# Two-layer token mixer with a top-k gated product-key expert feed-forward

A Trainium2 kernel in raw Bass, and a series of changes to it. Each change is traced through the code, then its result is given.

The kernel runs `LAYERS` = 2 layers over 256 tokens, each streaming weight tiles through a ring of `RING` = 4 raw slots: sync loads a tile, the scalar engine rounds its high part, the vector engine makes the low part, and the tensor engine multiplies the high and low parts into PSUM. After the mixing and query tiles, 128 "up" tiles fill the activations, which gates then scale before 128 "down" tiles accumulate the output. The gates reach the activations by two routes: indirect accumulating DMAs on the gpsimd queue add them into DRAM tables that are fetched back through `wt` and `wt2`, and for the remaining token sets `hots` builds one-hot operands that `scatter` multiplies into `gp` and `weigh` applies. Counting semaphores order all of it: `low_ready` and `product` for the tile ring, `hot1_ready`, `scattered` and `weighted` for the sets, and `landed`, `wt_in` and `weighed` for the tables.

## The inputs

The reference program's inputs, by name, type and shape:

~~~text
x: float32 [1, 256, 1024]
c: float32 [1, 1024]
norm1_g: float32 [2, 1024]
norm2_g: float32 [2, 1024]
w_mod: float32 [2, 1024, 6144]
b_mod: float32 [2, 6144]
conv_w_in: float32 [1, 1024, 3072]
conv_w: float32 [1, 3, 1024]
conv_w_out: float32 [1, 1024, 1024]
pool_w_in: float32 [1, 1024, 1024]
pool_w_grp: float32 [1, 4, 256, 256]
pool_scale: float32 [1, 1024]
pool_w_out: float32 [1, 1024, 1024]
peer_w_q: float32 [2, 1024, 2048]
peer_k1: float32 [2, 128, 128]
peer_k2: float32 [2, 128, 128]
peer_u: float32 [2, 16384, 1024]
peer_v: float32 [2, 16384, 1024]
final_g: float32 [1024]
~~~

## The kernel

This version passes the check below. Parts that the changes do not touch are left out, as marked.

~~~python
from contextlib import ExitStack
import concourse.bass as bass
from concourse import mybir
F32 = mybir.dt.float32
F32R = mybir.dt.float32r
BF16 = mybir.dt.bfloat16
U32 = mybir.dt.uint32
ALU = mybir.AluOpType
ACT = mybir.ActivationFunctionType
AX_X = mybir.AxisListType.X
P = 128
D = 1024
DC = D // P
T = 256
TC = T // P
LAYERS = 2
NEXT = 5
MODS = 6
HEADS = 8
KEYS = 128
TOPK = 16
HALF = KEYS // 2
EPS = 1e-6
RING = 4
AHEAD = 3
WINDOWS = (16, 8, 4, 2)
PAD = max(WINDOWS)
TAPS = 3
SET = 8
SETS = P // SET
PAIRS = SET // 2
LATE_T = 64
LATE_UP = 108
LATE_SETS = LATE_T // SET
LAYER_SETS = 2 * SETS - LATE_SETS
WAYS = 4
LATE_S = LATE_T * WAYS // P
LATE_K = TOPK // WAYS
LATE_GROUPS = HALF // 2
TURN = 76
FIRST_SET = 80
BANKS = 4
FOLDS = BANKS + KEYS - FIRST_SET
PARTS = 3
CHUNK = 1024
CHUNKS = KEYS * P // CHUNK
WRING = 4
WTILES = 2
GROUPS = KEYS // WTILES
LOWEST = -3.0e38
C_C, C_N1, C_N2 = 0, 8, 24
C_BM = 40
C_CW = C_BM + LAYERS * MODS * DC
C_PS = C_CW + TAPS * DC
C_FG = C_PS + DC
C_IOTA = C_FG + DC
C_EYE = C_IOTA + P
C_CNT = C_EYE + P
SMALL = C_CNT + len(WINDOWS) * PAD
HEAD = [(1, 0, 1), (1, 1, 1), (1, 2, 2), (1, 4, 2), (1, 6, 2), (0, 0, 2), (0, 2, 2), (0, 4, 2), (0, 6, 1), (0, 7, 1)]
STREAM = [[("conv_in", 24), ("conv_out", 8), ("query", 16), ("up", KEYS), ("down", KEYS)],
# ... lines 62 to 70 left out
    def __init__(self, eng, sem):
        self.eng, self.sem, self.n = eng, sem, 0
    def did(self, ins):
        ins.then_inc(self.sem, 1)
        self.n += 1
        return self.n
    def need(self, value):
        self.eng.wait_ge(self.sem, value)
    def link(self, ins):
        self.need(self.did(ins))
def program(nc, small, x_in, k_t, w_mod, conv_in, conv_out, query, up, down, pool_in, pool_group, pool_out,
            x_spill, out):
    AT, TILES = places()
# ... lines 84 to 88 left out
    with ExitStack() as ctx:
        def sb(name, shape, dt):
            return ctx.enter_context(nc.sbuf_tensor(name, shape, dt))
        def sem(name):
            return ctx.enter_context(nc.semaphore(name))
        A = sb("acts", [P, KEYS * T], F32)
# ... lines 95 to 116 left out
        table = [nc.dram_tensor(f"table{n}", (P * KEYS * P, 1), F32, kind="Internal").ap() for n in range(LAYERS)]
        rows = [v.rearrange("(p n) one -> p (n one)", p=P) for v in table]
        table2 = [nc.dram_tensor(f"late{n}", (P * KEYS * LATE_T, 1), F32, kind="Internal").ap() for n in range(LAYERS)]
        rows2 = [v.rearrange("(p n) one -> p (n one)", p=P) for v in table2]
        shelf = [nc.dram_tensor(f"shelf{n}", (LATE_S, P, 2 * P // WAYS), F32, kind="Internal").ap() for n in range(LAYERS)]
        wt2 = [mov_l[:, RING + n, 0:WTILES * LATE_T].bitcast(F32) for n in range(WRING)]
        hot1 = sb("hot1", [P, 2, PAIRS, PARTS, HALF, 2], BF16)
        hot2 = sb("hot2", [P, 2, PAIRS, P, 2], BF16)
        gate_rest = hot2[:].rearrange("p a b c d -> p (a b c d)").bitcast(F32)[:, 0:P]
        LN = P // WAYS
        spare = [gate[:, 0:LATE_T // 2].rearrange("p h n two -> p (h n two)").bitcast(F32)[:, 0:2 * LN],
                 idx1[:, 0:LATE_T].bitcast(F32), idx2[:, 0:LATE_T].bitcast(F32)]
        LATE_AT = [spare[0][:, 0:LN].bitcast(U32), spare[1].bitcast(U32)]
        LATE_GATE = [spare[0][:, LN:2 * LN], spare[2]]
        iota = sm[:, C_IOTA:C_IOTA + KEYS].bitcast(BF16).rearrange("p (n two) -> p n two", two=2)
        eye = sm[:, C_EYE:C_EYE + P]
        def part(a, n):
            return A[:, a:a + n]
        X = part(0, DC * T).rearrange("p (c t) -> p c t", c=DC)
        mtile = part(2048, 2 * D).rearrange("p (s n) -> p s n", s=2)
        ntile = part(10240, NEXT * D).rearrange("p (s n) -> p s n", s=NEXT)
        macc = part(4096, MODS * D).rearrange("p (m n) -> p m n", m=MODS)
        keys = part(15360, 2 * P).rearrange("p (s n) -> p s n", s=2)
# ... lines 140 to 152 left out
        Z = part(B0 + 2560, DC * T).rearrange("p (c t) -> p c t", c=DC)
        UP = part(B0 + 4864, DC * (PAD + T)).rearrange("p (c t) -> p c t", c=DC)
        W1 = part(B0 + 7168, 2 * (PAD + T)).rearrange("p (c t) -> p c t", c=2)
        W2 = part(B0 + 7936, 2 * (PAD + T)).rearrange("p (c t) -> p c t", c=2)
        WS = part(B0 + 8704, 2 * PAD).rearrange("p (c t) -> p c t", c=2)
        ROWS = TC * HEADS
        E = part(B0, TC * D).rearrange("p (tc n) -> p tc n", tc=TC)
        B1 = TURN * T
        Q = part(B1, 2 * HEADS * T).rearrange("p (n t) -> p n t", n=2 * HEADS)
        S = part(B1 + 4096, ROWS * 2 * KEYS)
        EQ = part(B1 + 8192, 2 * 2 * TOPK * TOPK)
        o = B1 + 9216
        SC = part(o, T)
        FL = part(o + 256, T).bitcast(U32)
        IDX = part(o + 512, 2 * T).bitcast(U32)
        LPLACE = part(o, P)
        PACK = part(o + 256, 2 * P).rearrange("p (q a n) -> p q a n", q=WAYS, a=2)
        AB = part(o + 1024, 4 * TOPK).bitcast(U32)
        EX = part(o + 1088, 2 * T)
        GT1 = part(o + 1600, P)
        PLACE = part(o + 1600 + P, TOPK)
        SUM = part(o + 1856, ROWS)
        RS = part(o + 1872, ROWS)
# ... lines 176 to 182 left out
        def psum(name, n):
            return ctx.enter_context(nc.psum_tensor(name, [P, n, 512], F32))
# ... lines 185 to 240 left out
        GROUP = range(AT[1, "pool_group"], AT[1, "pool_group"] + 4)
        def tile_row(s):
            return raw[:, s]
        def taken_of(n, v):
            return v[:, 0:D // 2] if isinstance(n, int) and n in GROUP else v
        def flat(t):
            return t[:].rearrange("p a b -> p (a b)")
        def side(m):
            return acc[:, m % 4] if m % 4 < 2 else ps[:, m % 4 - 2]
        def turned_back(c):
            b = (ps, acc)[c // 4]
            return b[:, c % 4 // 2, (c % 2) * T:(c % 2 + 1) * T]
        block = ctx.enter_context(nc.Block())
        @block.sync
        def _(sp):
            sp.sem_inc(mtile_used, 2)
            sp.sem_inc(next_used, NEXT)
            sp.dma_start(sm[:], small).then_inc(small_in, 16)
            def load(layer, name, j, s):
                n0 = AT[layer, name]
                static = isinstance(j, int)
                if not static or n0 + j >= RING:
                    sp.wait_ge(low_ready, j + (n0 - RING + 1))
                src = tiles_of[name, layer]
                src = src[j] if static else src[bass.ds(j, 1)].rearrange("a p n -> (a p) n")
                sp.dma_start(tile_row(s), src).then_inc(raw_full[s], 16)
            def load_mod(layer, m, k, t, slot):
                sp.wait_ge(mtile_used, t + 1)
                sp.dma_start(mtile[:, slot], w_mod[layer, k * P:(k + 1) * P, m * D:(m + 1) * D]
                             ).then_inc(mtile_in[slot], 16)
# ... lines 271 to 281 left out
            for t in range(1, 32):
# ... lines 283 to 289 left out
                if t in shift2:
# ... lines 291 to 294 left out
                    sp.dma_start(mhead[:, 1, n], w_mod[0, n * P:(n + 1) * P, 3 * D:4 * D]
                                 ).then_inc(shift2_in[n % 2], 16)
            def run(layer, name, tiles, first=0):
                with sp.Fori(0, tiles // RING) as i:
                    for s in range(RING):
                        load(layer, name, i * RING + (first + s), s)
            def clear(layer, at):
                cols = bass.ds(at, CHUNK) if not isinstance(at, int) else slice(at, at + CHUNK)
                sp.dma_start(rows[layer][:, cols], nothing).then_inc(zeroed[layer], 16)
            def clear_late(layer, n):
                at = HALF * LATE_T + n * CHUNK
                sp.dma_start(rows2[layer][:, at:at + CHUNK], nothing).then_inc(zeroed2[layer], 16)
            sp.wait_ge(const_ready, 5)
            for layer in range(LAYERS):
# ... lines 309 to 326 left out
                if layer == 0:
                    for j in range(8):
                        load(0, "up", j, j % RING)
                        clear(0, (8 + j) * CHUNK)
                    with sp.Fori(0, CHUNKS // 2) as i:
                        for s in range(RING):
                            load(0, "up", i * RING + (8 + s), s)
                            if s % 2:
                                clear(1, i * (2 * CHUNK) + s // 2 * CHUNK)
                    done = 8 + CHUNKS // 2 * RING
                    for n in range(LAYERS * LATE_T * HALF // CHUNK):
                        load(0, "up", done + n, n % RING)
                        clear_late(n % LAYERS, n // LAYERS)
                    done += LAYERS * LATE_T * HALF // CHUNK
                else:
                    done = 0
                run(layer, "up", LATE_UP - done, done)
                sp.wait_ge(shelved, 16 * LATE_S * (layer + 1))
                sp.wait_ge(hot1_ready, layer * LAYER_SETS + LATE_SETS)
                sp.dma_start(spare[0], shelf[layer][0]).then_inc(fetched, 16)
                for n in (1, 2):
                    sp.dma_start(spare[n], shelf[layer][1][:, (n - 1) * LN:n * LN]).then_inc(fetched, 16)
                run(layer, "up", KEYS - LATE_UP, LATE_UP)
                def fetch(i, s, free):
                    if free is not None:
                        sp.wait_ge(weighed, free)
                    n = WTILES * P
                    at = i * (WRING * n) + s * n
                    cols = bass.ds(at, n) if not isinstance(at, int) else slice(at, at + n)
                    sp.dma_start(wt[s], rows[layer][:, cols]).then_inc(wt_in[s], 16)
                for j in range(2 * RING):
                    load(layer, "down", j, j % RING)
                    if j < WRING:
                        if j == 0:
                            sp.wait_ge(landed, 16 * TOPK * HEADS * (layer + 1))
                        elif j == 1:
                            sp.wait_ge(product, AT[layer, "down"] + RING)
                        fetch(0, j, layer * GROUPS - WRING + j + 1 if layer else None)
                with sp.Fori(0, (HALF - 2 * RING) // RING) as i:
                    for s in range(RING):
                        load(layer, "down", i * RING + (2 * RING + s), s)
                        fetch(i + 1, s, i * WRING + (layer * GROUPS + s + 1))
                for q in range(RING):
                    load(layer, "down", HALF + q, q)
                    fetch(GROUPS // WRING - 1, q, (layer + 1) * GROUPS - 2 * WRING + q + 1)
                sp.wait_ge(wl_ready, (2 * layer + 1) * HALF)
                sp.wait_ge(spilled, 16 * (layer + 1))
                sp.dma_start(A[:, 0:DC * T], x_spill).then_inc(reloaded, 16)
                if layer == 1:
                    run(1, "down", HALF - RING, HALF + RING)
                else:
                    sp.dma_start(keys, k_t[1]).then_inc(keys_in, 16)
                    for j in range(HALF):
                        if j >= RING:
# ... lines 381 to 393 left out
        def _(pool):
            nc.gpsimd.memset(ones[:], 1.0).then_inc(const_ready, 1)
            nc.gpsimd.memset(eps[:], EPS).then_inc(const_ready, 1)
            nc.gpsimd.memset(zeros[:], 0.0).then_inc(const_ready, 1)
            nc.gpsimd.memset(macc[:, 2:MODS].rearrange("p m n -> p (m n)"), 0.0).then_inc(const_ready, 1)
            nc.gpsimd.memset(nothing, 0.0).then_inc(const_ready, 1)
            def add_gates(layer, p):
                pool.wait_ge(picked, layer * HEADS + p + 1)
                if layer or p:
                    pool.wait_ge(landed, 16 * TOPK * (layer * HEADS + p))
                for k in range(TOPK):
                    col = p * TOPK + k
                    nc.gpsimd.indirect_dma_start(
                        table[layer], bass.IndirectOffsetOnAxis(ap=DEST[:, col:col + 1], axis=0),
                        GT0[:, col:col + 1], None,
                        compute_op=ALU.add).then_inc(landed, 16)
            def add_late(layer, n, k):
                h, m = n // LATE_S, n % LATE_S
                if k == 0 and (layer or h):
                    pool.wait_ge(late_in[m], 16 * LATE_K * (layer * HEADS + h))
                col = h * LATE_K + k
                nc.gpsimd.indirect_dma_start(
                    table2[layer], bass.IndirectOffsetOnAxis(ap=LATE_AT[m][:, col:col + 1], axis=0),
                    LATE_GATE[m][:, col:col + 1], None,
                    compute_op=ALU.add).then_inc(late_in[m], 16)
            def fetch_late(layer, i, s, free):
                if free is not None:
                    pool.wait_ge(weighed2, free)
                n = WTILES * LATE_T
                at = i * (WRING * n) + (HALF * LATE_T + s * n)
                cols = bass.ds(at, n) if not isinstance(at, int) else slice(at, at + n)
                nc.gpsimd.dma_start(wt2[s], rows2[layer][:, cols]).then_inc(wt2_in[s], 16)
            for layer in range(LAYERS):
                pool.wait_ge(zeroed[layer], 16 * CHUNKS)
                for p in range(HEADS):
                    add_gates(layer, p)
                pool.wait_ge(landed, 16 * TOPK * HEADS * (layer + 1))
                pool.wait_ge(zeroed2[layer], 16 * (LATE_T * HALF // CHUNK))
                pool.wait_ge(fetched, 16 * 3 * (layer + 1))
                for n in range(LATE_S * HEADS):
                    for k in range(LATE_K):
                        add_late(layer, n, k)
                pool.wait_ge(product, AT[layer, "down"] + RING)
                for n in range(LATE_S):
                    pool.wait_ge(late_in[n], 16 * LATE_K * HEADS * (layer + 1))
                for s in range(WRING):
                    fetch_late(layer, 0, s, layer * LATE_GROUPS - WRING + s + 1 if layer else None)
                with pool.Fori(0, LATE_GROUPS // WRING - 1) as i:
                    for s in range(WRING):
                        fetch_late(layer, i + 1, s, i * WRING + (layer * LATE_GROUPS + s + 1))
        @block.scalar
        def _(act):
            act.sem_inc(evac_act, 2)
            act.sem_inc(evac_dve, 2)
            def round_tile(n, s):
                act.wait_ge(product, n + 1)
                nc.scalar.activation(taken_of(n, flat(high[s])), taken_of(n, tile_row(s)), ACT.Copy
                                     ).then_inc(high_ready, 1)
            def arrived(k, s):
                act.wait_ge(raw_full[s], k * 16)
            def ahead(i, n0, s):
                t = s + AHEAD
                arrived(i + (n0 // RING + t // RING + 1), t % RING)
                round_tile(i * RING + (n0 + t), t % RING)
            def second_half(i, n, bank_, to):
                act.wait_ge(product, i * RING + (n + 1 + RING))
                nc.scalar.activation(to, bank_[:, T:2 * T], ACT.Copy).then_inc(half_out, 1)
            def load_table(func):
                warm_count[0] += 1
                nc.scalar.activation(warm[:], eps[:], func).then_inc(warmed, 1)
                act.wait_ge(warmed, warm_count[0])
            warm_count = [0]
            def square(c):
                nc.scalar.activation(sq[:, c], X[:, c], ACT.Square).then_inc(sq_done, 1)
# ... lines 468 to 489 left out
            def flat2(v):
                return v.rearrange("p c t -> p (c t)")
            def split_z(free, ready):
                for c in range(DC):
                    act.wait_ge(*free(c))
                    act.wait_ge(*ready(c))
                    nc.scalar.activation(mov_h[:, c], Z[:, c], ACT.Copy).then_inc(mh_done, 1)
            def only_round(n0, tiles):
                with act.Fori(0, tiles // RING) as i:
                    for s in range(RING):
                        ahead(i, n0, s)
            def conv_in_rounds(n0):
                for t in range(3 * DC - 1):
                    ahead(t // RING, n0, t % RING)
                    if t % 3 == 0:
                        act.wait_ge(evac_dve, 2 + t)
                        act.wait_ge(product, n0 + t + 1 + RING)
                        nc.scalar.activation(cs[:, t // 3 % 2], ps[:, t % 2, 0:T], ACT.Copy).then_inc(evac_dve, 1)
                split_z(lambda c: (freed, c + 1), lambda c: (evac_dve, 2 + 3 * (c + 1)))
# ... lines 509 to 521 left out
            for layer in range(LAYERS):
# ... lines 523 to 527 left out
                else:
                    n0 = AT[1, "pool_in"]
                    for j in range(8):
                        ahead(j // RING, n0, j % RING)
                        act.wait_ge(product, n0 + j + 1 + RING)
                        nc.scalar.activation(UP[:, j, PAD:PAD + T], ps[:, j % 2, 0:T], ACT.Copy).then_inc(evac_dve, 1)
                    split_z(lambda c: (product, AT[1, "pool_group"] + RING), lambda c: (z_ready, c + 1))
                    n0 = AT[1, "pool_group"]
                    for j in range(4):
                        ahead(0, n0, j)
                        act.wait_ge(product, n0 + j + 1 + RING)
                        for c in range(2 * j, 2 * j + 2):
                            nc.scalar.activation(mov_h[:, c], side(j)[:, (c % 2) * T:(c % 2 + 1) * T], ACT.Copy,
# ... lines 541 to 545 left out
                for s in range(RING):
                    ahead(0, n0, s)
                    if s < 2:
                        act.wait_ge(product, n0 + s + 1 + RING)
                        nc.scalar.activation(A[:, B1 + s * T:B1 + (s + 1) * T], ps[:, s, 0:T], ACT.Copy
                                             ).then_inc(evac_act, 1)
# ... lines 552 to 561 left out
                def gelu(i, first, s):
                    ahead(i, n0 + first, s)
                    act.wait_ge(product, i * RING + (n0 + first + s + 1 + RING))
                    nc.scalar.activation(A[:, bass.ds(i * (RING * T) + (first + s) * T, T)],
                                         ps[:, s % 2, 0:T], ACT.Gelu).then_inc(evac_act, 1)
                def gelus(first, trips):
                    with act.Fori(0, trips) as i:
                        for s in range(RING):
                            gelu(i, first, s)
# ... lines 571 to 578 left out
                for j in range(8, FIRST_SET):
                    if j in exps:
                        p = exps[j]
                        act.wait_ge(soft_in, HEADS * layer + p + 1)
                        sc = SC[:, TC * p * TOPK:TC * (p + 1) * TOPK]
                        nc.scalar.activation(sc, sc, ACT.Exp).then_inc(soft_exp, 1)
# ... lines 585 to 588 left out
                def place(i, s):
                    return A[:, bass.ds(i * (RING * T) + (FIRST_SET + s) * T, T)]
                def gelu_sum(i, s):
                    act.wait_ge(folded, i * RING + (k0 + s + 1))
                    nc.scalar.activation(place(i, s), place(i, s), ACT.Gelu).then_inc(evac_act, 1)
                for s in range(RING):
# ... lines 595 to 607 left out
                def last_gelu(j):
                    act.wait_ge(folded, k0 + j - FIRST_SET + 1)
                    h = A[:, j * T:(j + 1) * T]
                    nc.scalar.activation(h, h, ACT.Gelu).then_inc(evac_act, 1)
                def weight(g, s, group, late=None):
                    act.wait_ge(weighed, group + (layer * GROUPS + 1))
                    if late is not None:
                        act.wait_ge(weighed2, late + (layer * LATE_GROUPS + 1))
                    nc.scalar.activation(mov_h[:, s], A[:, bass.ds(g * T, T)] if not isinstance(g, int)
                                         else A[:, g * T:(g + 1) * T], ACT.Copy).then_inc(wh_ready, 1)
                for j in range(KEYS - RING, KEYS):
                    if j == KEYS - 1:
                        last_gelu(j - RING)
                        act.wait_ge(weighted, layer * LAYER_SETS + SETS)
                        for s in range(2):
                            act.wait_ge(block_left, layer * RING + s + 1)
# ... lines 624 to 655 left out
                def evac(b):
                    act.wait_ge(acc_done, 3 * layer + b + 1)
                    nc.scalar.activation(E[:, b % 2, (b // 2) * 512:(b // 2 + 1) * 512], acc[:, b, :], ACT.Copy
                                         ).then_inc(acc_out_act, 1)
                def squares(c0):
                    for c in range(c0, c0 + DC // 2):
                        act.wait_ge(x_ready, layer * DC + c + 1)
                        square(c)
# ... lines 664 to 674 left out
        def _(dve):
            steps = Steps(dve, step)
            did, need, link = steps.did, steps.need, steps.link
            def turn(v, n):
                return v.rearrange("p (r n) -> p r n", n=n)
# ... lines 680 to 685 left out
            def slot(n):
                rest_of(n + AHEAD)
# ... lines 688 to 698 left out
            def add_mod(m, tile, k, first):
                c = cact[:, k:k + 1]
                if first:
                    return nc.vector.tensor_scalar(macc[:, m], tile, c, None, ALU.mult)
                return nc.vector.scalar_tensor_tensor(macc[:, m], tile, c, macc[:, m], ALU.mult, ALU.add)
# ... lines 704 to 726 left out
            def quarters(m):
                nc.vector.tensor_reduce(msum[:, m], macc[:, m].rearrange("p (j i) -> p j i", i=32), AX_X, ALU.add,
                                        apply_transpose=True).then_inc(quarters_done, 1)
# ... lines 730 to 755 left out
                def scaled(c):
                    dst = xr[:, c] if k < 4 else A[:, B0 + c * T:B0 + (c + 1) * T]
                    nc.vector.scalar_tensor_tensor(dst, X[:, c], weight[:, c:c + 1], gp[:, 0, T:2 * T], ALU.mult,
                                                   ALU.mult).then_inc(xr_done, 1)
# ... lines 760 to 786 left out
            def bank(n0, j):
                slot(n0 + j)
                dve.wait_ge(product, n0 + j + 1 + RING)
                return ps[:, j % 2, 0:T]
            def use_mtile(m, k, t, slot_):
                dve.wait_ge(mtile_in[slot_], t)
                add_mod(m, mtile[:, slot_], k, False).then_inc(mtile_used, 1)
# ... lines 794 to 830 left out
                def beside():
                    slot(n0 + tile[0])
                    tile[0] += 1
                def four(p):
                    return [(r, side, S[:, (2 * p + r) * 2 * KEYS + side * KEYS:][:, 0:KEYS])
                            for r in range(2) for side in range(2)]
                def index(p, r, side):
                    a = ((2 * p + r) * 2 + side) * TOPK
                    return IDX[:, a:a + TOPK]
                def best(p, r):
                    a = (2 * p + r) * TOPK
                    return SC[:, a:a + TOPK], FL[:, a:a + TOPK]
# ... lines 843 to 988 left out
                def ways(v):
                    return v[t].rearrange("p (h q k) -> p h q k", h=HEADS, q=WAYS)
                def to(a):
                    return PACK[t, :, a].rearrange("p q (h k) -> p h q k", h=HEADS)
# ... lines 993 to 999 left out
            def hots(half, k):
                u = k % 2
                def over(v, n):
                    v = v[:, k * SET:(k + 1) * SET].rearrange("p (h two) -> p h two", two=2)
                    return v.unsqueeze(2).broadcast_to([P, PAIRS, n, 2])
                def number(a, b):
                    return iota[:, a:b].unsqueeze(1).broadcast_to([P, PAIRS, b - a, 2])
# ... lines 1007 to 1012 left out
                nc.vector.tensor_tensor(
                    hot1[:, u].rearrange("p h n e two -> p (h n) e two"),
                    eq.unsqueeze(2).broadcast_to([P, PAIRS, PARTS, HALF, 2]).rearrange("p h n e two -> p h n (e two)"),
                    parts.unsqueeze(2).broadcast_to([P, PAIRS * PARTS, HALF, 2]), ALU.mult).then_inc(hot1_ready, 1)
            def weigh(layer, half, k):
                u = k % 2
                dve.wait_ge(scattered, layer * LAYER_SETS + half * (SETS - LATE_SETS) + k + 1)
                a = A[:, half * B0:half * B0 + HALF * T].rearrange("p (g t) -> p g t", t=T)
                a = a[:, :, P + k * SET:P + (k + 1) * SET]
                g = gp[:, u, :].rearrange("p (t g) -> p g t", t=SET)
                nc.vector.tensor_tensor(a, a, g, ALU.mult).then_inc(weighted, 1)
            def weigh_first(layer, q):
                dve.wait_ge(wt_in[q % WRING], 16 * (layer * (GROUPS // WRING) + q // WRING + 1))
                a = A[:, WTILES * q * T:WTILES * (q + 1) * T].rearrange("p (g t) -> p g t", t=T)[:, :, 0:P]
                nc.vector.tensor_tensor(a, a, wt[q % WRING].rearrange("p (g t) -> p g t", t=P),
                                        ALU.mult).then_inc(weighed, 1)
            def weigh_late(layer, q):
                dve.wait_ge(wt2_in[q % WRING], 16 * (layer * (LATE_GROUPS // WRING) + q // WRING + 1))
                g0 = HALF + WTILES * q
                a = A[:, g0 * T:(g0 + WTILES) * T].rearrange("p (g t) -> p g t", t=T)[:, :, P:P + LATE_T]
                nc.vector.tensor_tensor(a, a, wt2[q % WRING].rearrange("p (g t) -> p g t", t=LATE_T),
                                        ALU.mult).then_inc(weighed2, 1)
            halves = [0]
            def fold(bank_, at):
                halves[0] += 1
                dve.wait_ge(half_out, halves[0])
                return nc.vector.tensor_tensor(A[:, at:at + T], bank_[:, 0:T], A[:, at:at + T], ALU.add)
            def two_sets(half, k):
                for n in range(2):
                    weigh(layer, half, k + n)
                for n in range(2, 4):
                    if k + n < SETS:
                        hots(half, k + n)
            for layer in range(LAYERS):
                if layer == 0:
# ... lines 1048 to 1050 left out
                    for j in range(DC):
# ... lines 1052 to 1055 left out
                        if j < DC - 1:
                            slot(n0 + 3 * j + 1)
                        dve.wait_ge(product, n0 + 3 * j + 2 + RING)
                        p = ps[:, (3 * j + 1) % 2, 0:T]
                        dve.wait_ge(evac_dve, 2 + 3 * j + 1)
# ... lines 1061 to 1069 left out
                        else:
                            split_z(0, 4)
                        dve.wait_ge(product, n0 + 3 * j + 3 + RING)
                        need(three)
                        nc.vector.tensor_tensor(Z[:, j], ps[:, (3 * j + 2) % 2, 0:T], cv[:, 2],
# ... lines 1075 to 1148 left out
                def low_weight(g):
                    if g < KEYS:
                        s = g % RING
                        dve.wait_ge(wh_ready, g + (layer * KEYS + 1))
                        nc.vector.tensor_tensor(mov_l[:, s], A[:, g * T:(g + 1) * T], mov_h[:, s].bitcast(F32),
                                                ALU.subtract).then_inc(wl_ready, 1)
# ... lines 1155 to 1161 left out
                for j in range(FIRST_SET, KEYS):
# ... lines 1163 to 1166 left out
                    if j == FIRST_SET + 16:
                        dve.wait_ge(shelved, 16 * LATE_S * (layer + 1))
                    slot(n0 + j)
                    fold(side(j - FIRST_SET), j * T).then_inc(folded, 1)
# ... lines 1171 to 1180 left out
                weigh_first(layer, 1)
                low_weight(2)
                hots(1, LATE_SETS)
                hots(1, LATE_SETS + 1)
                dve.wait_ge(evac_act, 2 + (layer + 1) * (16 + KEYS))
                for j in range(HALF):
                    slot(n0 + j)
                    if j + AHEAD < HALF:
                        low_weight(j + AHEAD)
                    if j < 7:
                        if j % 2 == 0:
                            weigh_first(layer, j // 2 + 2)
                    else:
                        weigh_first(layer, j - 1)
                    if j % 8 == (2 if j >= 8 else 3) and j // 8 * 2 < SETS - LATE_SETS:
                        two_sets(1, j // 8 * 2 + LATE_SETS)
                    if j >= HALF - 3:
                        weigh_late(layer, j - (HALF - 3))
                for g in range(AHEAD):
                    low_weight(HALF + g)
                for j in range(HALF - AHEAD):
                    slot(n0 + HALF + j)
# ... lines 1203 to 1221 left out
                def evac(b):
                    nc.vector.tensor_copy(E[:, b % 2, (b // 2) * 512:(b // 2 + 1) * 512], acc[:, b, :]
                                          ).then_inc(acc_out_dve, 1)
# ... lines 1225 to 1237 left out
                for c in range(1, DC // 2):
# ... lines 1239 to 1241 left out
                    nc.vector.tensor_tensor(total, sq[:, 0] if c == 1 else total, sq[:, c],
                                            ALU.add).then_inc(half_done, 1)
                dve.wait_ge(product, n0 + KEYS + RING)
                evac(3)
                add_to_x(DC // 2)
# ... lines 1247 to 1250 left out
        def _(pe):
# ... lines 1252 to 1265 left out
            def add_quarters(m0, m1):
                pe.wait_ge(mod_taken, 4 * sums[0])
                sums[0] += 1
                quartered[0] += m1 - m0
                pe.wait_ge(quarters_done, quartered[0])
                n = D // 32
                nc.tensor.matmul(gp[:, 1, m0 * n:m1 * n], same32[:],
                                 msum[:, m0:m1].rearrange("p m n -> p (m n)"),
                                 start=True, stop=True).then_inc(msum_done, 1)
            def keep_warm(n):
                for _ in range(n):
                    nc.tensor.matmul(acc[:, 3, 0:P], zeros[:], zeros[:], start=True, stop=True)
# ... lines 1278 to 1283 left out
            def square_sums(k, c0, c1):
                for c in range(c0, c1):
                    pe.wait_ge(sq_done, DC * k + c + 1)
                    token_sums(sq[:, c], c == 0, c == DC - 1)
            def total_sums(k):
                pe.wait_ge(total_done, (k // 2 + 1) * (DC - 2))
                token_sums(total, True, False)
                square_sums(k, DC - 1, DC)
# ... lines 1292 to 1298 left out
            def moving(c):
                pe.wait_ge(ml_done, moved[0] * DC + c + 1)
            def first_two(layer, name, evac, evac0):
                late = name == "conv_in"
                pe.wait_ge(low_ready, AT[layer, name] + (1 if late else 2))
                pe.wait_ge(evac, evac0 + 2)
                def one(s, w, m, c, first, last):
                    return nc.tensor.matmul(ps[:, s, 0:T], w[s][:, c], m[:, c], start=first, stop=last)
# ... lines 1307 to 1312 left out
                if late:
                    pe.wait_ge(low_ready, AT[layer, name] + 2)
                    for c in range(DC):
                        one(1, low, mov_h, c, False, False)
                lag = DC // 2
                for c in range(DC + lag):
                    if c < DC:
                        moving(c)
                        ins = one(0, high, mov_l, c, False, c == DC - 1)
                        if c == DC - 1:
                            ins.then_inc(product, 1)
                    if c >= lag:
                        ins = one(1, high, mov_l, c - lag, False, c - lag == DC - 1)
                ins.then_inc(product, 1)
            def three(dst, s, c, mv, first, last, skip=False):
                for n, (w, m) in enumerate(((high, mov_h), (high, mov_l), (low, mov_h))):
# ... lines 1329 to 1348 left out
            def project(layer, name, i, s, evac, evac0, last=False):
                pe.wait_ge(low_ready, i * RING + (AT[layer, name] + s + 1))
                pe.wait_ge(evac, i * RING + (evac0 + s + 1))
                for c in range(0 if name == "query" else DC):
# ... lines 1353 to 1362 left out
                else:
                    ins.then_inc(product, 1)
            def run(layer, name, tiles, evac, evac0, behind_norm=False):
                if behind_norm:
                    first_two(layer, name, evac, evac0)
                for s in range(2 if behind_norm else 0, RING):
                    project(layer, name, 0, s, evac, evac0)
                n = tiles // RING - 2
                if n:
                    with pe.Fori(0, n) as i:
                        for s in range(RING):
                            project(layer, name, i, RING + s, evac, evac0)
                for s in range(tiles - RING, tiles):
                    project(layer, name, 0, s, evac, evac0, name == "conv_in" and s == tiles - 1)
                if name != "query":
                    moved[0] += 1
            for layer in range(LAYERS):
# ... lines 1380 to 1401 left out
                else:
                    pe.wait_ge(evac_act, 2 + out_act)
                    run(1, "pool_in", 8, evac_dve, 32, True)
                    for s in range(RING):
                        pe.wait_ge(low_ready, AT[1, "pool_group"] + s + 1)
                        if s == 2:
                            pe.wait_ge(evac_dve, 2 + 32 + 8)
                        for oc in range(2):
                            for kc in range(2):
                                pe.wait_ge(ml_done, moved[0] * DC + 2 * s + kc + 1)
                                ins = three(side(s)[:, oc * T:(oc + 1) * T], s, 2 * oc + kc, 2 * s + kc,
                                            kc == 0, kc == 1)
                        ins.then_inc(product, 1)
                    moved[0] += 1
                    run(1, "pool_out", 8, evac_dve, 44)
# ... lines 1417 to 1422 left out
                def up_tile(i, first, s, per=RING):
                    pe.wait_ge(low_ready, i * per + (n0 + first + s + 1))
                    pe.wait_ge(evac_act, i * per + (out_act + 16 + first + s + 1))
                    for c in range(DC):
                        ins = three(ps[:, s % 2, 0:T], s % RING, c, c, c == 0, c == DC - 1)
                    ins.then_inc(product, 1)
                def scores(n):
                    if n == 0:
# ... lines 1431 to 1433 left out
                        pe.wait_ge(mod_taken, 4 * sums[0])
                    else:
                        pe.wait_ge(score_out, 8 * layer + n - 1)
                    for q in range(4):
                        tc, hs = q // 2, 2 * n + q % 2
                        ins = nc.tensor.matmul(gp[:, n % 2, q * P:(q + 1) * P], Q[:, hs, tc * P:(tc + 1) * P],
                                               keys[:, hs % 2], start=True, stop=True)
                    ins.then_inc(score_done, 1)
                def scatter(half, i, k, per=0):
                    k0 = layer * LAYER_SETS + half * SETS
                    u = k % 2
                    pe.wait_ge(hot1_ready, i * per + (k0 + k + 1))
                    for j in range(SET):
                        for n in range(PARTS):
                            ins = nc.tensor.matmul(gp[:, u, j * HALF:(j + 1) * HALF], hot2[:, u, j // 2, :, j % 2],
                                                   hot1[:, u, j // 2, n, :, j % 2], start=(n == 0),
                                                   stop=(n == PARTS - 1))
                    ins.then_inc(scattered, 1)
                for n in range(8):
# ... lines 1453 to 1468 left out
                def late_tile(i, s, freeing=False):
                    pe.wait_ge(low_ready, i * 12 + (n0 + FIRST_SET + s + 1))
                    pe.wait_ge(folded, i * 12 + (layer * FOLDS + s + 1))
                    side_by_side(side(s), s % RING, freeing).then_inc(product, 1)
                    if s % 6 == 3:
                        scatter(0, i, s // 6 * 2, 4)
# ... lines 1475 to 1485 left out
                for half in range(2):
                    def down_banks(s, banks, closing, opening=False):
                        for b in banks:
                            tok = slice(b % 2 * P, (b % 2 + 1) * P)
                            cols = slice(b // 2 * 512, (b // 2 + 1) * 512)
                            for n, (v, w) in enumerate(((high, mov_h), (low, mov_h), (high, mov_l))):
                                ins = nc.tensor.matmul(acc[:, b, :], w[:, s, tok], flat(v[s])[:, cols],
                                                       start=(opening and n == 0),
                                                       stop=(closing and n == 2), skip_group_check=True)
                            if closing and b < 3:
                                ins.then_inc(acc_done, 1)
                        return ins
                    def arrived(i, s, per=RING):
                        pe.wait_ge(low_ready, i * per + (n0 + half * HALF + s + 1))
                        pe.wait_ge(wl_ready, i * per + (layer * KEYS + half * HALF + s + 1))
                    def down_tile(i, s, per=RING, opening=False):
                        arrived(i, s, per)
                        down_banks(s % RING, range(4), False, opening).then_inc(product, 1)
                    if half == 0:
                        for s in range(8):
                            down_tile(0, s, 8, s == 0)
                            if s == 2:
                                scatter(1, 0, 0, 2)
                                scatter(1, 0, 1, 2)
                        late = (SETS - LATE_SETS) // 2
                        with pe.Fori(0, late - 1) as i:
                            for s in range(8):
                                down_tile(i, 8 + s, 8)
                                if s == 1:
                                    scatter(1, i, 2, 2)
                                    scatter(1, i, 3, 2)
                        with pe.Fori(0, HALF // 8 - late) as i:
                            for s in range(8):
                                down_tile(i, 8 * late + s, 8)
                    else:
                        with pe.Fori(0, HALF // RING - 2) as i:
                            for s in range(RING):
                                down_tile(i, s)
                        for s in range(RING):
                            down_tile(HALF // RING - 2, s)
                        for s in range(RING):
                            arrived(HALF // RING - 1, s)
                            down_banks(s, (0, 1), s == RING - 1)
                def turn_back(c0):
                    pe.wait_ge(acc_out_act, 2 * layer + c0 // 4 + 1)
                    pe.wait_ge(acc_out_dve, 2 * layer + c0 // 4 + 1)
                    for c in range(c0, c0 + DC // 2):
                        for tc in range(TC):
                            ins = nc.tensor.transpose(turned_back(c)[:, tc * P:(tc + 1) * P],
                                                      E[:, tc, c * P:(c + 1) * P], eye)
                        if c % 2:
                            ins.then_inc(back, 1)
                for s in range(RING):
                    down_banks(s, (2, 3), s == RING - 1).then_inc(product, 1)
                    if s == 0:
                        if layer == 0:
                            pe.wait_ge(weighted, LAYER_SETS)
                            add_quarters(0, NEXT)
                        turn_back(0)
                pe.wait_ge(half_done, (layer + 1) * (DC // 2 - 1))
                token_sums(total, True, False)
                turn_back(DC // 2)
                square_sums(2 * layer + 2, DC // 2, DC)
                keep_warm(12)
            spread(4)
def kernel(**inputs):
# ... lines 1552 to 1555 left out
    def chunks(v):
        v = v.reshape(-1, DC, P)
        return v.transpose(2, 0, 1).reshape(P, -1)
    def tiles(w):
        k, n = w.shape
        return w.reshape(k // P, P, n // P, P).transpose(2, 1, 0, 3).reshape(n // P, P, k)
# ... lines 1562 to 1589 left out
    for name, v in arrays.items():
        arrays[name] = v = np.ascontiguousarray(v)
        args.append(nc.dram_tensor(name, v.shape, mybir.dt.from_np(v.dtype), kind="ExternalInput").ap())
    x_spill = nc.dram_tensor("x_spill", (P, DC * T), F32, kind="Internal").ap()
    out = nc.dram_tensor("out", (P, DC * T), F32, kind="ExternalOutput").ap()
# ... lines 1595 to 1599 left out
~~~

## The check

Each version is built for the chip and then run in the instruction-level simulator with its race detector on. The run must end, and the outputs must be finite and agree with the reference within bounds. A version can fail by a data race (a PSUM bank conflict among them), a semaphore race, a deadlock, NaN or inf, wrong values, a read of memory that it has not written, or a refusal by the build. The simulator fills memory that was never written with NaN and refuses most reads of bytes that still belong to an earlier tile.

## Change 1, to the kernel above

~~~diff
--- before.py
+++ after.py
@@ -29,11 +29,11 @@
 SET = 8
 SETS = P // SET
 PAIRS = SET // 2
-LATE_T = 64
-LATE_UP = 108
+LATE_T = 80
+LATE_UP = 112
 LATE_SETS = LATE_T // SET
 LAYER_SETS = 2 * SETS - LATE_SETS
-WAYS = 4
+WAYS = 8
 LATE_S = LATE_T * WAYS // P
 LATE_K = TOPK // WAYS
 LATE_GROUPS = HALF // 2
@@ -124,10 +124,11 @@
         hot2 = sb("hot2", [P, 2, PAIRS, P, 2], BF16)
         gate_rest = hot2[:].rearrange("p a b c d -> p (a b c d)").bitcast(F32)[:, 0:P]
         LN = P // WAYS
-        spare = [gate[:, 0:LATE_T // 2].rearrange("p h n two -> p (h n two)").bitcast(F32)[:, 0:2 * LN],
-                 idx1[:, 0:LATE_T].bitcast(F32), idx2[:, 0:LATE_T].bitcast(F32)]
-        LATE_AT = [spare[0][:, 0:LN].bitcast(U32), spare[1].bitcast(U32)]
-        LATE_GATE = [spare[0][:, LN:2 * LN], spare[2]]
+        old = gate[:, 0:LATE_T // 2].rearrange("p h n two -> p (h n two)").bitcast(F32)
+        spare = [old[:, n * 2 * LN:(n + 1) * 2 * LN] for n in range(LATE_S - 2)]
+        spare += [v[:, 0:LATE_T].bitcast(F32)[:, 0:2 * LN] for v in (idx1, idx2)]
+        LATE_AT = [v[:, 0:LN].bitcast(U32) for v in spare]
+        LATE_GATE = [v[:, LN:2 * LN] for v in spare]
         iota = sm[:, C_IOTA:C_IOTA + KEYS].bitcast(BF16).rearrange("p (n two) -> p n two", two=2)
         eye = sm[:, C_EYE:C_EYE + P]
         def part(a, n):
@@ -334,18 +335,18 @@
                             if s % 2:
                                 clear(1, i * (2 * CHUNK) + s // 2 * CHUNK)
                     done = 8 + CHUNKS // 2 * RING
-                    for n in range(LAYERS * LATE_T * HALF // CHUNK):
+                    for n in range(3 * RING):
                         load(0, "up", done + n, n % RING)
-                        clear_late(n % LAYERS, n // LAYERS)
-                    done += LAYERS * LATE_T * HALF // CHUNK
+                        if n < LAYERS * LATE_T * HALF // CHUNK:
+                            clear_late(n % LAYERS, n // LAYERS)
+                    done += 3 * RING
                 else:
                     done = 0
                 run(layer, "up", LATE_UP - done, done)
                 sp.wait_ge(shelved, 16 * LATE_S * (layer + 1))
                 sp.wait_ge(hot1_ready, layer * LAYER_SETS + LATE_SETS)
-                sp.dma_start(spare[0], shelf[layer][0]).then_inc(fetched, 16)
-                for n in (1, 2):
-                    sp.dma_start(spare[n], shelf[layer][1][:, (n - 1) * LN:n * LN]).then_inc(fetched, 16)
+                for n in range(LATE_S):
+                    sp.dma_start(spare[n], shelf[layer][n]).then_inc(fetched, 16)
                 run(layer, "up", KEYS - LATE_UP, LATE_UP)
                 def fetch(i, s, free):
                     if free is not None:
@@ -356,12 +357,12 @@
                     sp.dma_start(wt[s], rows[layer][:, cols]).then_inc(wt_in[s], 16)
                 for j in range(2 * RING):
                     load(layer, "down", j, j % RING)
-                    if j < WRING:
-                        if j == 0:
-                            sp.wait_ge(landed, 16 * TOPK * HEADS * (layer + 1))
-                        elif j == 1:
-                            sp.wait_ge(product, AT[layer, "down"] + RING)
-                        fetch(0, j, layer * GROUPS - WRING + j + 1 if layer else None)
+                    if j == 0:
+                        sp.wait_ge(landed, 16 * TOPK * HEADS * (layer + 1))
+                    elif j == RING - 1:
+                        sp.wait_ge(product, AT[layer, "down"] + RING)
+                    for q in ({0: (0,), RING - 1: (1, 2, 3)}.get(j, ())):
+                        fetch(0, q, layer * GROUPS - WRING + q + 1 if layer else None)
                 with sp.Fori(0, (HALF - 2 * RING) // RING) as i:
                     for s in range(RING):
                         load(layer, "down", i * RING + (2 * RING + s), s)
@@ -429,7 +430,7 @@
                     add_gates(layer, p)
                 pool.wait_ge(landed, 16 * TOPK * HEADS * (layer + 1))
                 pool.wait_ge(zeroed2[layer], 16 * (LATE_T * HALF // CHUNK))
-                pool.wait_ge(fetched, 16 * 3 * (layer + 1))
+                pool.wait_ge(fetched, 16 * LATE_S * (layer + 1))
                 for n in range(LATE_S * HEADS):
                     for k in range(LATE_K):
                         add_late(layer, n, k)
@@ -1440,7 +1441,7 @@
                                                keys[:, hs % 2], start=True, stop=True)
                     ins.then_inc(score_done, 1)
                 def scatter(half, i, k, per=0):
-                    k0 = layer * LAYER_SETS + half * SETS
+                    k0 = (2 * layer + half) * SETS
                     u = k % 2
                     pe.wait_ge(hot1_ready, i * per + (k0 + k + 1))
                     for j in range(SET):
@@ -1507,16 +1508,12 @@
                             if s == 2:
                                 scatter(1, 0, 0, 2)
                                 scatter(1, 0, 1, 2)
-                        late = (SETS - LATE_SETS) // 2
-                        with pe.Fori(0, late - 1) as i:
+                        with pe.Fori(0, HALF // 8 - 1) as i:
                             for s in range(8):
                                 down_tile(i, 8 + s, 8)
                                 if s == 1:
                                     scatter(1, i, 2, 2)
                                     scatter(1, i, 3, 2)
-                        with pe.Fori(0, HALF // 8 - late) as i:
-                            for s in range(8):
-                                down_tile(i, 8 * late + s, 8)
                     else:
                         with pe.Fori(0, HALF // RING - 2) as i:
                             for s in range(RING):
@@ -1539,7 +1536,7 @@
                     down_banks(s, (2, 3), s == RING - 1).then_inc(product, 1)
                     if s == 0:
                         if layer == 0:
-                            pe.wait_ge(weighted, LAYER_SETS)
+                            pe.wait_ge(weighted, 2 * SETS)
                             add_quarters(0, NEXT)
                         turn_back(0)
                 pe.wait_ge(half_done, (layer + 1) * (DC // 2 - 1))
~~~

The change raises `LATE_T`, `LATE_UP` and `WAYS`, re-cuts `spare`, regroups the first `wt` fetches, and rewrites the counts of `scatter` in terms of `SETS` and its loop in terms of `HALF`. Two things are to be checked: whether the slices of `spare` lie in bytes of `gate`, `idx1` and `idx2` no longer read, and whether the counts awaited on `hot1_ready` and `weighted` are reached by `hots` and `weigh`.

With `WAYS = 8`, `LATE_S` is 5 and `LN` is 16, so each `spare` slice has 32 F32 columns. Their bytes describe tokens 128 to 191, which are sets 0 to 7. The second half starts at `hots(1, LATE_SETS)`, set 10, and sync writes the slices behind a `hot1_ready` wait for ten sets. This place holds.

In the second half `hots` builds sets 10 and 11, then `two_sets` adds 12 to 15; `k + n < SETS` bars more. With the first half's 16, layer 0 raises `hot1_ready` to 22. `scatter` has `k0` = 16 there: the calls at `s == 2` ask for 17 and 18, and trip i asks for 2i + 19 and 2i + 20. Trip 2 asks for 23.

The next `hots` is in layer 1, behind `dve.wait_ge(product, n0 + KEYS + RING)`, which needs all 128 down tiles. The tensor engine stands behind down tile 25, so neither side moves. `weighted` also stops at 22, short of 32, but that wait lies after the first half's tiles.

Verdict: it deadlocks.

Result: the version deadlocked.

~~~text
DeadlockException: Deadlock detected!
simulate(): machine quiescent with 53 timeline(s) still parked — deadlock:
  core 0 I-12071: parked on DeviceAcquire { device: Engine { engine: PE, component: WAIT_STAGE }, role: OTHER, parts: DeviceParts { mask: 65535, mode: 0 } }
  core 0 I-12071: parked on SemWait { wait: SyncWait { sync_type: semaphore, id: 194, ant_name: Some("hot1_ready"), wait_mode: sem_ge_reg, wait_value: None, wait_reg: Some("PE_tmp_12068") }, receive_overhead_ns: 29 }
  core 0 I-12072: parked on DeviceAcquire { device: Engine { engine: PE, component: WAIT_STAGE }, role: OTHER, parts: DeviceParts { mask: 65535, mode: 0 } }
  core 0 I-12073: parked on DeviceAcquire { device: Engine { engine: PE, component: WAIT_STAGE }, role: OTHER, parts: DeviceParts { mask: 65535, mode: 0 } }
[cut]
~~~

## Change 2, to the kernel above

~~~diff
--- before.py
+++ after.py
@@ -1440,7 +1440,7 @@
                                                keys[:, hs % 2], start=True, stop=True)
                     ins.then_inc(score_done, 1)
                 def scatter(half, i, k, per=0):
-                    k0 = layer * LAYER_SETS + half * SETS
+                    k0 = (2 * layer + half) * SETS
                     u = k % 2
                     pe.wait_ge(hot1_ready, i * per + (k0 + k + 1))
                     for j in range(SET):
@@ -1507,16 +1507,12 @@
                             if s == 2:
                                 scatter(1, 0, 0, 2)
                                 scatter(1, 0, 1, 2)
-                        late = (SETS - LATE_SETS) // 2
-                        with pe.Fori(0, late - 1) as i:
+                        with pe.Fori(0, HALF // 8 - 1) as i:
                             for s in range(8):
                                 down_tile(i, 8 + s, 8)
                                 if s == 1:
                                     scatter(1, i, 2, 2)
                                     scatter(1, i, 3, 2)
-                        with pe.Fori(0, HALF // 8 - late) as i:
-                            for s in range(8):
-                                down_tile(i, 8 * late + s, 8)
                     else:
                         with pe.Fori(0, HALF // RING - 2) as i:
                             for s in range(RING):
@@ -1539,7 +1535,7 @@
                     down_banks(s, (2, 3), s == RING - 1).then_inc(product, 1)
                     if s == 0:
                         if layer == 0:
-                            pe.wait_ge(weighted, LAYER_SETS)
+                            pe.wait_ge(weighted, 2 * SETS)
                             add_quarters(0, NEXT)
                         turn_back(0)
                 pe.wait_ge(half_done, (layer + 1) * (DC // 2 - 1))
~~~

The change makes `scatter` count from `(2 * layer + half) * SETS`, runs it in every trip of a single down-tile loop, and makes the layer-0 wait on `weighted` ask for `2 * SETS`. Two things are to be checked: whether `hots` raises `hot1_ready` to every count that `scatter` awaits, and whether `weigh` raises `weighted` to `2 * SETS` before that wait.

`LATE_SETS` is 8. In the second half the vector engine calls `hots(1, LATE_SETS)` and `hots(1, LATE_SETS + 1)`, and `two_sets` adds sets 10 to 15 at j = 3, 10 and 18; at j = 26 the test `k + n < SETS` bars sets 16 and 17. Those 8 increments follow the first half's 16, so layer 0 leaves `hot1_ready` at 24. On the tensor engine `k0` is 16: the calls at `s == 2` ask for 17 and 18, and trip i of the loop asks for 2i + 19 and 2i + 20. Trip 3 asks for 25.

The next `hots` belongs to layer 1, which the vector engine enters only past `dve.wait_ge(product, n0 + KEYS + RING)`. That count needs all 128 down tiles, and the tensor engine is held behind down tile 33. Each waits for the other.

`weigh` runs 16 + 8 = 24 times in layer 0, short of the 32 in `pe.wait_ge(weighted, 2 * SETS)`. That wait comes after the first half's tiles, so the first circle closes before it.

Verdict: it deadlocks.

Result: the version deadlocked.

~~~text
DeadlockException: Deadlock detected!
simulate(): machine quiescent with 53 timeline(s) still parked — deadlock:
  core 0 I-11928: parked on DeviceAcquire { device: Engine { engine: PE, component: WAIT_STAGE }, role: OTHER, parts: DeviceParts { mask: 65535, mode: 0 } }
  core 0 I-11928: parked on SemWait { wait: SyncWait { sync_type: semaphore, id: 191, ant_name: Some("hot1_ready"), wait_mode: sem_ge_reg, wait_value: None, wait_reg: Some("PE_tmp_11925") }, receive_overhead_ns: 29 }
  core 0 I-11929: parked on DeviceAcquire { device: Engine { engine: PE, component: WAIT_STAGE }, role: OTHER, parts: DeviceParts { mask: 65535, mode: 0 } }
  core 0 I-11930: parked on DeviceAcquire { device: Engine { engine: PE, component: WAIT_STAGE }, role: OTHER, parts: DeviceParts { mask: 65535, mode: 0 } }
[cut]
~~~

## Change 3, to the kernel above

~~~diff
--- before.py
+++ after.py
@@ -356,12 +356,12 @@
                     sp.dma_start(wt[s], rows[layer][:, cols]).then_inc(wt_in[s], 16)
                 for j in range(2 * RING):
                     load(layer, "down", j, j % RING)
-                    if j < WRING:
-                        if j == 0:
-                            sp.wait_ge(landed, 16 * TOPK * HEADS * (layer + 1))
-                        elif j == 1:
-                            sp.wait_ge(product, AT[layer, "down"] + RING)
-                        fetch(0, j, layer * GROUPS - WRING + j + 1 if layer else None)
+                    if j == 0:
+                        sp.wait_ge(landed, 16 * TOPK * HEADS * (layer + 1))
+                    elif j == RING - 1:
+                        sp.wait_ge(product, AT[layer, "down"] + RING)
+                    for q in ({0: (0,), RING - 1: (1, 2, 3)}.get(j, ())):
+                        fetch(0, q, layer * GROUPS - WRING + q + 1 if layer else None)
                 with sp.Fori(0, (HALF - 2 * RING) // RING) as i:
                     for s in range(RING):
                         load(layer, "down", i * RING + (2 * RING + s), s)
~~~

The change issues the fetches into `wt[1]` to `wt[3]` together after down tile `RING - 1` is loaded, behind one wait on `product`. Two things are to be checked: whether the `low_ready` waits in `load` for down tiles 1 to 3 can be met before `weigh_first` needs `wt_in[1]`, and whether `wt[1]` to `wt[3]` are free when the grouped fetches write them.

`load` for down tile j waits for `low_ready` at j + (n0 - RING + 1), so tiles 1, 2 and 3 need the low parts of up tiles 125, 126 and 127. The vector engine makes these through `slot(n0 + j)`, which works `AHEAD` = 3 tiles forward, inside `for j in range(FIRST_SET, KEYS)`. `weigh_first(layer, 1)`, which waits on `wt_in[1]`, stands after that loop. The `product` wait needs only the up tiles' matmuls. Nothing that sync awaits here depends on `wt[1]`.

The dictionary gives q = 0 at j = 0 and q = 1, 2, 3 at j = 3, so `landed` and `product` both precede the three fetches on the sync queue, as they did before the change. `product` at `AT[layer, "down"] + RING` means every up tile's matmuls are done. In layer 1 the `weighed` waits are 64 - 4 + q + 1 = 62, 63 and 64; slot q was last read by `weigh_first(0, 60 + q)`, increment 61 + q. Each slot still gets 1 + 14 + 1 = 16 fetches per layer, the `GROUPS // WRING` that `weigh_first` counts by.

Verdict: it passes the check.

Result: the version passed the check.
